# Feed-forward second product: pre-split operand sums kept in DRAM for all three windows, with a new feed pace and new engine placement for weight sums

A Trainium2 kernel in Tile, reviewed for correctness before it was run.

## The reference

~~~python
import math
import jax, jax.numpy as jnp
from jax import lax
import numpy as np
D_MODEL = 1024
BATCH = 1
SEQ = 1024
DEPTH = 1
PLE_DIM = 256
D_FF = 2816
EPS = 1e-6
GLA_HEADS = 4
GLA_DK = 128
GLA_DV = 256
GLA_LOWRANK = 16
GLA_TAU = 16.0
GLA_CHUNK = 64
DSA_HEADS = 8
DSA_LATENT = 128
IDX_HEADS = 8
IDX_DIM = 64
TOPK_MAX = 256
Q_BLOCK = 128
REL_BUCKETS = 32
REL_MAX_DIST = 128
IN_SIZES = (
    GLA_HEADS * GLA_DK,
    GLA_HEADS * GLA_DK,
    GLA_HEADS * GLA_DV,
    GLA_HEADS * GLA_DV,
    GLA_LOWRANK,
    DSA_HEADS * DSA_LATENT,
    DSA_LATENT,
    IDX_HEADS * IDX_DIM,
    IDX_DIM,
    IDX_HEADS,
    2 * D_MODEL,
)
D_IN = sum(IN_SIZES)
kernel_name = "gla_dsa_parallel_hybrid_macaron"
def rms_norm(x, g):
    xf = x.astype(jnp.float32)
    y = xf * lax.rsqrt(jnp.mean(xf * xf, axis=-1, keepdims=True) + EPS)
    return (y * g.astype(jnp.float32)).astype(x.dtype)
def swiglu(x, w_in, w_out):
    gate, up = jnp.split(x @ w_in, 2, axis=-1)
    return (jax.nn.silu(gate) * up) @ w_out
def t5_bucket(dist):
    max_exact = REL_BUCKETS // 2
    d = jnp.maximum(dist, 0)
    ratio = jnp.maximum(d, 1).astype(jnp.float32) / max_exact
    large = max_exact + (jnp.log(ratio) / math.log(REL_MAX_DIST / max_exact)
                         * (REL_BUCKETS - max_exact)).astype(jnp.int32)
    large = jnp.minimum(large, REL_BUCKETS - 1)
    return jnp.where(d < max_exact, d, large)
def gla_chunked(q, k, v, log_a):
    B, H, S, dk = q.shape
    dv = v.shape[-1]
    C = GLA_CHUNK
    N = S // C
    def to_chunks(t):
        return jnp.moveaxis(t.reshape(B, H, N, C, t.shape[-1]), 2, 0)
    causal = jnp.tril(jnp.ones((C, C), dtype=bool))[:, :, None]
    def step(state, inp):
        qi, ki, vi, gi = inp
        b = jnp.cumsum(gi.astype(jnp.float32), axis=2)
        o_inter = jnp.einsum('bhtd,bhde->bhte', qi * jnp.exp(b), state)
        diff = b[:, :, :, None, :] - b[:, :, None, :, :]
        decay = jnp.exp(jnp.where(causal, diff, -jnp.inf))
        scores = jnp.einsum('bhtd,bhsd,bhtsd->bhts', qi, ki, decay)
        o_intra = jnp.einsum('bhts,bhse->bhte', scores, vi)
        b_last = b[:, :, -1:, :]
        k_dec = ki * jnp.exp(b_last - b)
        new_state = (jnp.exp(b_last[:, :, 0, :])[..., None] * state
                     + jnp.einsum('bhsd,bhse->bhde', k_dec, vi))
        return new_state, o_inter + o_intra
    state0 = jnp.zeros((B, H, dk, dv), jnp.float32)
    _, out = lax.scan(step, state0, (to_chunks(q), to_chunks(k), to_chunks(v), to_chunks(log_a)))
    return jnp.moveaxis(out, 0, 2).reshape(B, H, S, dv)
def dsa_attention(q, c_kv, q_idx, k_idx, w_idx, rel_bias):
    B, S, H, dc = q.shape
    top_k = min(TOPK_MAX, S // 4)
    nb = S // Q_BLOCK
    key_pos = jnp.arange(S, dtype=jnp.int32)
    bidx = jnp.arange(B)[:, None, None]
    def blocks(t):
        return jnp.moveaxis(t.reshape(B, nb, Q_BLOCK, *t.shape[2:]), 1, 0)
    def one_block(args):
        blk, qb, qib, wb = args
        q_pos = blk * Q_BLOCK + jnp.arange(Q_BLOCK, dtype=jnp.int32)
        dots = jnp.einsum('bthd,bsd->bths', qib, k_idx).astype(jnp.float32) * (IDX_DIM ** -0.5)
        w = wb.astype(jnp.float32) * (IDX_HEADS ** -0.5)
        score = jnp.einsum('bths,bth->bts', jax.nn.relu(dots), w)
        causal = key_pos[None, :] <= q_pos[:, None]
        score = jnp.where(causal[None], score, -jnp.inf)
        _, sel = lax.top_k(score, top_k)
        valid = sel <= q_pos[None, :, None]
        kv_sel = c_kv[bidx, sel]
        bias = rel_bias[t5_bucket(q_pos[None, :, None] - sel)]
        logits = (jnp.einsum('bthc,btkc->bthk', qb, kv_sel).astype(jnp.float32) * (dc ** -0.5)
                  + jnp.moveaxis(bias, -1, 2).astype(jnp.float32))
        logits = jnp.where(valid[:, :, None, :], logits, -jnp.inf)
        probs = jax.nn.softmax(logits, axis=-1)
        return jnp.einsum('bthk,btkc->bthc', probs.astype(kv_sel.dtype), kv_sel)
    out = lax.map(one_block, (jnp.arange(nb, dtype=jnp.int32), blocks(q), blocks(q_idx), blocks(w_idx)))
    return jnp.moveaxis(out, 0, 1).reshape(B, S, H, dc)
def hybrid_mixer(u, w_in, alpha_w, alpha_b, gla_norm_g, gla_w_out, ckv_g, dsa_w_out, rel_bias, w_out):
    B, S, _ = u.shape
    split_pts = np.cumsum(IN_SIZES)[:-1].tolist()
    (gq, gk, gv, gr, ga, dq, dkv, iq, ik, iw, gates) = jnp.split(u @ w_in, split_pts, axis=-1)
    def heads(t, n):
        return t.reshape(B, S, n, -1).transpose(0, 2, 1, 3)
    log_a = jax.nn.log_sigmoid((ga @ alpha_w + alpha_b).astype(jnp.float32)) / GLA_TAU
    o = gla_chunked(heads(gq, GLA_HEADS) * (GLA_DK ** -0.5), heads(gk, GLA_HEADS),
                    heads(gv, GLA_HEADS), heads(log_a, GLA_HEADS))
    o = rms_norm(o, gla_norm_g.reshape(GLA_HEADS, 1, GLA_DV)).astype(u.dtype)
    o = o.transpose(0, 2, 1, 3).reshape(B, S, GLA_HEADS * GLA_DV) * jax.nn.silu(gr)
    y_gla = o @ gla_w_out
    c_kv = rms_norm(dkv, ckv_g)
    od = dsa_attention(dq.reshape(B, S, DSA_HEADS, DSA_LATENT), c_kv,
                       iq.reshape(B, S, IDX_HEADS, IDX_DIM), ik, iw, rel_bias)
    y_dsa = od.reshape(B, S, DSA_HEADS * DSA_LATENT) @ dsa_w_out
    g_gla, g_dsa = jnp.split(jax.nn.sigmoid(gates), 2, axis=-1)
    return (g_gla * y_gla + g_dsa * y_dsa) @ w_out
def setup_inputs(seed: int = 0) -> dict:
    key = jax.random.key(seed)
    ks = jax.random.split(key, 24)
    L, D, F = DEPTH, D_MODEL, D_FF
    def dense(k, shape, fan_in):
        return jax.random.normal(k, shape, jnp.float32) * (fan_in ** -0.5)
    def gain(k, shape):
        return 1.0 + 0.05 * jax.random.normal(k, shape, jnp.float32)
    return {
        "x": jax.random.normal(ks[0], (BATCH, SEQ, D), jnp.float32),
        "p": jax.random.normal(ks[1], (DEPTH, BATCH, SEQ, PLE_DIM), jnp.float32),
        "ffn1_norm": gain(ks[2], (L, D)),
        "ffn1_w_in": dense(ks[3], (L, D, 2 * F), D),
        "ffn1_w_out": dense(ks[4], (L, F, D), F),
        "mix_norm": gain(ks[5], (L, D)),
        "mix_w_in": dense(ks[6], (L, D, D_IN), D),
        "gla_alpha_w": dense(ks[7], (L, GLA_LOWRANK, GLA_HEADS * GLA_DK), GLA_LOWRANK),
        "gla_alpha_b": 0.1 * jax.random.normal(ks[8], (L, GLA_HEADS * GLA_DK), jnp.float32),
        "gla_out_norm": gain(ks[9], (L, GLA_HEADS * GLA_DV)),
        "gla_w_out": dense(ks[10], (L, GLA_HEADS * GLA_DV, D), GLA_HEADS * GLA_DV),
        "ckv_norm": gain(ks[11], (L, DSA_LATENT)),
        "dsa_w_out": dense(ks[12], (L, DSA_HEADS * DSA_LATENT, D), DSA_HEADS * DSA_LATENT),
        "rel_bias": 0.5 * jax.random.normal(ks[13], (REL_BUCKETS, DSA_HEADS), jnp.float32),
        "mix_w_out": dense(ks[14], (L, D, D), D),
        "ffn2_norm": gain(ks[15], (L, D)),
        "ffn2_w_in": dense(ks[16], (L, D, 2 * F), D),
        "ffn2_w_out": dense(ks[17], (L, F, D), F),
        "ple_norm": gain(ks[18], (L, D)),
        "ple_w_gate": dense(ks[19], (L, D, D), D),
        "ple_w_proj": dense(ks[20], (L, PLE_DIM, D), PLE_DIM),
        "final_norm": gain(ks[21], (D,)),
    }
def reference(x, p, ffn1_norm, ffn1_w_in, ffn1_w_out, mix_norm, mix_w_in, gla_alpha_w, gla_alpha_b,
              gla_out_norm, gla_w_out, ckv_norm, dsa_w_out, rel_bias, mix_w_out, ffn2_norm, ffn2_w_in,
              ffn2_w_out, ple_norm, ple_w_gate, ple_w_proj, final_norm):
    h = x
    for i in range(DEPTH):
        h = h + 0.5 * swiglu(rms_norm(h, ffn1_norm[i]), ffn1_w_in[i], ffn1_w_out[i])
        h = h + hybrid_mixer(rms_norm(h, mix_norm[i]), mix_w_in[i], gla_alpha_w[i], gla_alpha_b[i],
                             gla_out_norm[i], gla_w_out[i], ckv_norm[i], dsa_w_out[i], rel_bias,
                             mix_w_out[i])
        h = h + 0.5 * swiglu(rms_norm(h, ffn2_norm[i]), ffn2_w_in[i], ffn2_w_out[i])
        hn = rms_norm(h, ple_norm[i])
        h = h + jax.nn.sigmoid(hn @ ple_w_gate[i]) * (p[i] @ ple_w_proj[i])
    return rms_norm(h, final_norm)
_drawn_inputs = setup_inputs
def setup_inputs(seed=0):
    import zlib
    import numpy as np
    out = dict(_drawn_inputs(seed))
    spreads = {}
    factors = {'gla_alpha_b': 4.714,
     'gla_out_norm': 11.206,
     'ckv_norm': 8.0,
     'ffn2_norm': 3.299,
     'ple_norm': 55.328}
    for name, (base, spread) in spreads.items():
        noise = np.random.default_rng([zlib.crc32(name.encode()), seed]).standard_normal(out[name].shape)
        drawn = base * np.exp(spread * noise) if base else spread * noise
        out[name] = __import__('jax').numpy.asarray(drawn.astype(out[name].dtype))
    for name, factor in factors.items():
        out[name] = (out[name] * factor).astype(out[name].dtype)
    return out
~~~

## The kernel before

This version passed the check below.

Parts that the change does not touch are left out, as marked.

~~~python
import collections
import math
from contextlib import ExitStack
import numpy as np
import concourse.bass as bass
import concourse.tile as tile
from concourse import mybir
F32 = mybir.dt.float32
FR = mybir.dt.float32r
U8 = mybir.dt.uint8
I32 = mybir.dt.int32
AF = mybir.ActivationFunctionType
ALU = mybir.AluOpType
AX = mybir.AxisListType
NOSYNC = mybir.DependencyInfo(mybir.DependencyClass.NoSync, mybir.DependencyReason.DATA)
PSUM = bass.MemoryType.PSUM
DRAM = bass.MemoryType.DRAM
P = 128
T = 1024
KD = 8
NF = 22
KP = KD // 2
FP = NF // 2
WINDOWS = ((0, 4), (4, 8), (8, 11))
ORDER = (0, 1, 2, 3, 4, 5, 6, 7)
AHEAD = 4
EPS = 1e-6
TOPK_PACE = 7.0
LAT_SHARE = 0.99
H = 4
LEVELS = (1, 2, 4, 8, 16, 32, 64)
AH = 8
SCALE = 128.0 ** -0.5
LOW31 = 2 ** 31 - 1
TINY = 2.0 ** -126
SIGNED = 6
TOPK_ROUND = 5.0
FUTURE = -2.0e38
NEG = -1.0e30
SEVEN = (1, 5, 6, 3, 7, 2, 4)
BLOCKS = ((1, 1), (1, 2), (2, 1), (2, 2))
BANK = {1: 0, 6: 0, 7: 0, 4: 0, 5: 1, 3: 1, 2: 2}
G1, GM, G2, GP, GF, GO = (8 * i for i in range(6))
GAB, GCK, NG = 48, 52, 53
MISC, IQ, DKV, GQ, GK, GV, DQ, GR, GT = 0, 1, 5, 6, 10, 14, 22, 30, 38
def F(ap):
    return ap.bitcast(F32)
class Layer:
    def __init__(self, tc, a):
        self.tc, self.nc, self.a = tc, tc.nc, a
        self.pe = None
        self.te, self.ve, self.ac, self.pl = (_InOrder(tc, getattr(tc.nc, e)) for e in ("tensor", "vector", "scalar", "gpsimd"))
    def pool(self, name, bufs=1, side=None, space=None):
        kw = {}
        if space is not None:
            kw["space"] = space
        if space is not DRAM:
            kw["reuse_waits"] = "tile"
        if side is not None:
            kw["side"] = side
        cm = self.tc.tile_pool(name=name, bufs=bufs, **kw)
        return cm
    def unit(self, pool, tag, name, dtype=F32, bufs=None, shape=(P, T)):
        kw = {} if bufs is None else {"bufs": bufs}
        return pool.tile(list(shape), dtype, tag=tag, name=name, **kw)
    def banks(self, **tags):
        if self.pe is not None:
            self.pe.close()
        self.pe = ExitStack()
        self.pp = self.pe.enter_context(self.pool("ps" + "".join(tags), space=PSUM))
        self.tags = tags
        self.turn = {"d": 0, "s": 0}
    def psum(self, shape, dtype, tag=None, name=None):
        if tag in self.tags:
            return self.pp.tile(shape, dtype, tag=tag, name=name, bufs=self.tags[tag])
        more = {"d": "e", "s": "t"}[tag]
        own = {"d": 2, "s": 1}[tag]
        n = own + self.tags.get(more, 0)
        i = self.turn[tag]
        self.turn[tag] = (i + 1) % n
        if i < own:
            return self.pg.tile(shape, dtype, tag=tag, name=name, bufs=own)
        return self.pp.tile(shape, dtype, tag=more, name=name, bufs=self.tags[more])
    def raw(self, src, kt, small=None):
        if small is not None:
            raw = small.tile([P, kt * P], F32, tag="m", name="wr")
        else:
            raw = self.wp.tile([P, kt * P], F32, tag="wr", name="wr", bufs=4)
        self.nc.sync.dma_start(raw, src)
        return raw
    def weight(self, src, kt, small=None, ac=None, eng=None, raw=None):
# ... lines 92 to 94 left out
        if small is not None:
            wh, wl = (small.tile([P, kt * P], FR, tag="m", name=n) for n in ("wh", "wl"))
        else:
            wh, wl = (self.wp.tile([P, kt * P], FR, tag="w", name=n, bufs=5) for n in ("wh", "wl"))
        (ac or nc.scalar).activation(wh, raw, AF.Copy)
        (eng or self.weng).tensor_tensor(wl, raw, F(wh), op=ALU.subtract)
        return wh, wl
    def dense(self, src, kt, xs, w=None, halves=(0, 1), te=None, mid=None, order=None):
        te = te or self.nc.tensor
        wh, wl = w or self.weight(src, kt)
        ps = {h: self.psum([P, 512], F32, tag="d", name="pd") for h in halves}
        for i, k in enumerate(order or range(kt)):
            self.column(te, ps, (wh, wl), k, xs[k], i == 0, i == kt - 1)
            if mid is not None and i == kt - 3:
                next(mid, None)
        return [(slice(h * 512, h * 512 + 512), ps[h]) for h in halves]
    def column(self, te, ps, w, k, x, first, last):
        (wh, wl), (xh, xl) = w, x
        ks = slice(k * P, (k + 1) * P)
        for ww, moving in ((wh, (xh, xl)), (wl, (xh,))):
            for h in ps:
                for v in moving:
                    te.matmul(ps[h], ww[:, ks], v[:, h * 512:h * 512 + 512],
                              start=first and ww is wh and v is xh, stop=last and ww is wl)
    def split(self, src, pool, tag, gain=None, ac=None, eng=None):
        ac, eng = ac or self.nc.scalar, eng or self.nc.vector
        xh = pool.tile([P, T], FR, tag=tag, name="xh")
        xl = pool.tile([P, T], FR, tag=tag, name="xl")
        if gain is None:
            ac.activation(xh, src, AF.Copy)
            eng.tensor_tensor(xl, src, F(xh), op=ALU.subtract)
        else:
            g = self.gains[:, gain:gain + 1]
            ac.activation(xh, src, AF.Copy, scale=g)
            eng.scalar_tensor_tensor(xl, src, g, F(xh), op0=ALU.mult, op1=ALU.subtract)
        return xh, xl
    def rfactor(self, ss, n, out, direct=True, c0=0, c1=8):
        for _ in self.rsteps(ss, n, out, self.nc.tensor, direct, c0, c1):
            pass
    def rsteps(self, ss, n, out, te, direct=True, c0=0, c1=8):
        nc = self.nc
        nb = c1 - c0
        r = self.rp.tile([P, 8], F32, tag="r8", name="r8", bufs=2)[:, :nb]
# ... lines 138 to 155 left out
        rt = self.rp.tile([P, P], F32, tag="rt", name="rt", bufs=1)
        nc.vector.tensor_copy(rt[:nb, :], pt[:nb, :P])
        row = self.dr.tile([nb, P], F32, name="d_r")
# ... lines 159 to 161 left out
    def products(self, a, w, plain):
        jobs = [_Job(a[w + "i"][f], KP, f < plain) for f in range(NF)]
        for wi, (k0, k1) in enumerate(WINDOWS):
            jobs += [_Job(a[f"{w}o{wi}"][n], k1 - k0) for n in range(KP)]
        return jobs
    def start(self, jobs):
# ... lines 168 to 171 left out
    def load7(self):
        if self.loaded < len(self.jobs):
            j = self.jobs[self.loaded]
            self.loaded += 1
            for r, row in enumerate(((2, 1), (1, 1))):
                t = self.wp.tile([P, 1024], F32, tag="wr", name="wr", bufs=4)
# ... lines 178 to 181 left out
    def sums7(self, job, step, eng=None):
        if job >= len(self.jobs):
            return
        j = self.jobs[job]
        p, x, y, op = (
            (5, (2, 1), (2, 2), ALU.add), (6, 5, (1, 1), ALU.subtract),
            (3, (1, 2), 6, ALU.subtract), (7, (1, 1), (2, 1), ALU.subtract))[step]
        x, y = (j.blk[v] if isinstance(v, tuple) else j.w[v] for v in (x, y))
        if p != 7:
            j.w[p] = self.wsp.tile([P, 512], F32, tag="ws", name="ws")[:, :j.n]
        (eng or self.pl).tensor_tensor(j.w[p], x, y, op=op)
    def headrest(self, src, n):
        w = self.wp.tile([P, 2, 512], FR, tag="w", name="w", bufs=5)
        self.ac.activation(w[:, 0, :n], src, AF.Copy)
        self.ve.tensor_tensor(w[:, 1, :n], src, F(w[:, 0, :n]), op=ALU.subtract)
        return w
    def split7(self):
        job, q = self.next
        if job < len(self.jobs):
            j = self.jobs[job]
            self.ready.append(self.headrest(j.blk[BLOCKS[q]] if j.plain else j.w[SEVEN[q]], j.n))
            self.next = (job, q + 1) if q < (3 if j.plain else 6) else (job + 1, 0)
    def seven(self, job):
        j, ps = self.jobs[job], {}
        for q, p in enumerate(SEVEN):
            at = BANK[p]
            new = at not in ps
            if new:
                ps[at] = self.psum([P, 512], F32, tag="d", name="pd")
            w = self.ready.pop(0)
            for i in range(j.n // P):
                x = j.ops[p][i]
                for ww, half in ((0, 0), (0, 1), (1, 0)):
                    self.te.matmul(ps[at], w[:, ww, i * P:(i + 1) * P], x[:, half * 512:half * 512 + 512],
                                   start=new and i == 0 and ww == 0 and half == 0,
                                   stop=(i + 1) * P == j.n and ww == 1, skip_group_check=True)
            j.done(p, ps[at])
            self.split7()
            step = q - 3 if job == 0 else q
            if 0 <= step < 4:
                self.sums7(job + 1, step, self.ve if job in self.crowded else None)
            if step == 3:
                self.load7()
            for f in self.todo.pop((job, q), []):
                f()
            yield q
    def later(self, job, q, f):
        self.todo[job + q // 7, q % 7].append(f)
    def head(self, src, pool, tag, gain=None):
        o = pool.tile([P, T], FR, tag=tag, name="xo")
# ... lines 232 to 234 left out
            self.ac.activation(o[:, :512], src, AF.Copy, scale=gain)
        return o
    def rest(self, o, src, gain=None):
        if gain is None:
            self.ve.tensor_tensor(o[:, 512:], src, F(o[:, :512]), op=ALU.subtract)
        else:
            self.ve.scalar_tensor_tensor(o[:, 512:], src, gain, F(o[:, :512]), op0=ALU.mult, op1=ALU.subtract)
    def part(self, src, pool, tag):
        o = self.head(src, pool, tag)
        self.rest(o, src)
        return o
    def ffn(self, x, square, R, rs, gain2, d, keep, pool, hp, xa, follow, beside=None):
        nc = self.nc
        plain = sum(j.plain for j in self.jobs)
        lo, hi = slice(0, 512), slice(512, 1024)
        self.crowded = (NF - 1, NF)
        place = x.place
        def m(name="m"):
            return pool.tile([P, 512], F32, tag="m", name=name)
        if plain:
            for _ in range(4):
                self.split7()
            for j in range(KD):
                x.tile(j)
            for j in range(KD):
                square(j, x.hs[j])
            self.split7()
            self.split7()
            self.load7()
            x.sums(5)
            x.scaled()
            self.split7()
            self.split7()
            self.load7()
        ops = [{p: [None] * (k1 - k0) for p in SEVEN} for k0, k1 in WINDOWS]
        H = [None] * KD
        hid, ts, sp = d["hid"], d["ts"], d["sp"]
        def source(p, j):
            t, h = {1: (hid[2 * j], lo), 2: (hid[2 * j + 1], lo), 3: (hid[2 * j + 1], hi), 5: (ts[2 * j], lo),
                    4: (ts[2 * j], hi), 6: (ts[2 * j + 1], lo), 7: (ts[2 * j + 1], hi)}[p]
            return t[:, h]
        def feed(wi):
            k0, k1 = WINDOWS[wi]
            todo = [(p, i) for p in SEVEN for i in range(k1 - k0)]
            n, asked = len(todo), []
            def ask():
                while todo and len(asked) < 6:
                    p, i = todo.pop(0)
                    t = None
                    if wi or p not in (5, 6):
                        t = m("b")
                        nc.sync.dma_start(t, source(p, k0 + i))
                    asked.append((t, p, i))
            ask()
            yield 0
            for c in range(n):
                ask()
                t, p, i = asked.pop(0)
                if t is None:
                    pl, tag = place(p)
                    ops[wi][p][i] = o = pl.tile([P, T], FR, tag=tag, name="xo")
                    nc.sync.dma_start(F(o), sp[2 * i + p - 5])
                else:
                    ops[wi][p][i] = self.part(t, *place(p))
                yield c + 1
        def bring(n):
            for j in (2 * n, 2 * n + 1):
                H[j] = hp.tile([P, T], F32, tag="h", name="hr")
                nc.sync.dma_start(H[j], (keep or self.a["xT"])[j])
        us = {}
        def sums(f):
            b1, b2 = us.pop(f - 1), us.pop(f)
            def apart(p, src):
                if f < 2 * WINDOWS[0][1]:
                    xh, xl = (pool.tile([P, 512], FR, tag="m", name="m") for _ in range(2))
                    self.ac.activation(xh, src, AF.Copy)
                    self.ve.tensor_tensor(xl, src, F(xh), op=ALU.subtract)
                    for h, t in ((lo, xh), (hi, xl)):
                        nc.sync.dma_start(sp[f - 1 + p - 5][:, h], F(t))
            ta, tb = (hp.tile([P, T], F32, tag="h", name="ts") for _ in range(2))
            self.later(f + 1, 2, lambda: (
                self.ve.tensor_tensor(ta[:, lo], b1[:, hi], b1[:, lo], op=ALU.subtract),
                self.pl.tensor_tensor(tb[:, hi], b2[:, hi], b1[:, hi], op=ALU.subtract)))
            self.later(f + 1, 4, lambda: self.ve.tensor_tensor(tb[:, lo], b2[:, hi], ta[:, lo], op=ALU.subtract))
            self.later(f + 1, 5, lambda: (
                self.pl.tensor_tensor(ta[:, hi], b2[:, lo], tb[:, lo], op=ALU.subtract),
                nc.sync.dma_start(ts[f - 1], ta), nc.sync.dma_start(ts[f], tb)))
            self.later(f + 1, 3, lambda: apart(5, ta[:, lo]))
            self.later(f + 1, 5, lambda: apart(6, tb[:, lo]))
        def hidden(f):
            g = pool.tile([P, T], F32, tag="t", name="g")
            u = us[f] = (hp if f or plain else pool).tile([P, T], F32, tag="h" if f or plain else "t", name="u")
            tt = self.ve.tensor_tensor
            def times_r(t, h):
                (self.ve if f in self.crowded else self.pl).tensor_tensor(t, t, R[:, h], op=ALU.mult)
            def final(A):
                self.ve.scalar_tensor_tensor(u[:, lo], A, 0.5, g[:, lo], op0=ALU.mult, op1=ALU.mult)
                nc.sync.dma_start(hid[f], u)
                if f % 2:
                    sums(f)
            def done(p, ps):
                if p in (1, 5, 6):
                    t, h = {1: (g, lo), 5: (u, hi), 6: (g, hi)}[p]
                    self.ac.activation(t[:, h], ps, AF.Copy)
# ... lines 339 to 342 left out
                elif p == 4:
                    self.ve.scalar_tensor_tensor(u[:, hi], u[:, hi], 0.5, g[:, hi], op0=ALU.mult, op1=ALU.mult)
                    self.ac.activation(g[:, lo], g[:, lo], AF.Silu)
                    times_r(g[:, lo], lo)
                    self.later(f + 1, 1, lambda: final(ps))
                else:
                    h = lo if p == 2 else hi
# ... lines 350 to 359 left out
            held = []
            return done if f or plain else first
        def added(n, begin):
            def done(p, ps):
                i, h = {1: (0, lo), 5: (1, hi), 6: (0, hi), 3: (0, hi), 7: (1, hi), 2: (0, lo), 4: (1, lo)}[p]
                if begin and p == 1:
                    for x in (2 * n, 2 * n + 1):
                        H[x] = hp.tile([P, T], F32, tag="h", name="hr")
                t = H[2 * n + i][:, h]
                if begin and p in (1, 5, 6, 4):
                    self.ac.activation(t, ps, AF.Copy)
                else:
                    self.ve.tensor_tensor(t, t, ps, op=ALU.add)
            return done
        def late(x, h):
            t = m()
            nc.sync.dma_start(t, (keep or self.a["xT"])[x][:, h])
            self.later(NF + 2, 2 * x + (h is hi), lambda: self.ve.tensor_tensor(H[x][:, h], H[x][:, h], t, op=ALU.add))
        for f in range(plain, NF):
            self.jobs[f].ops = x.xs
        for wi in range(len(WINDOWS)):
            for n in range(KP):
                j = self.jobs[NF + wi * KP + n]
                j.ops, j.done = ops[wi], added(n, wi == 0 and n == 0)
        pps, ws = [], []
        def matmuls(f, kp, i, a, h, first, last):
            w, o, ps = ws[f][2 * a + i], x.alone[2 * kp + i, h], pps[f][a, h]
            ks = slice(kp * P, (kp + 1) * P)
            for ww, v in ((0, 0), (0, 512), (1, 0)):
                self.te.matmul(ps, w[:, ww, ks], o[:, v:v + 512], start=first and ww == 0 and v == 0,
                               stop=last and ww == 1)
        def evacuate(f):
            g = pool.tile([P, T], F32, tag="t", name="g")
            u = us[f] = (pool.tile([P, T], F32, tag="t", name="u") if f + 1 < plain else
                         hp.tile([P, T], F32, tag="h", name="u"))
# ... lines 395 to 402 left out
        if plain:
            pps.append({(a, h): self.psum([P, 512], F32, tag="d", name="pd") for a in range(2) for h in (0, 512)})
            ws.append([self.ready.pop(0) for _ in BLOCKS])
            for kp in range(KP):
                for a, i in ((a, i) for a in range(2) for i in range(2)) if kp == KP - 1 else \
                        ((a, i) for i in range(2) for a in range(2)):
                    for h in (0, 512):
                        matmuls(0, kp, i, a, h, kp == 0 and i == 0, kp == KP - 1 and i == 1)
            pps.append({})
            ws.append([self.ready.pop(0) for _ in BLOCKS])
            for a, h in ((0, 0), (0, 512), (1, 0), (1, 512)):
# ... lines 414 to 421 left out
                for kp in range(KP):
                    for i in range(2):
                        matmuls(1, kp, i, a, h, kp == 0 and i == 0, kp == KP - 1 and i == 1)
            self.sums7(plain, 0, self.ve)
            self.split7()
# ... lines 427 to 432 left out
            self.split7()
            self.later(plain, 1, lambda: evacuate(1))
            self.later(plain, 0, lambda: x.sums(4))
            for q in (1, 2):
                self.later(plain, q, lambda q=q: x.rests(4, (2 * q - 2, 2 * q - 1)))
        else:
            end = KD - 1
            self.later(0, 0, lambda: (x.tile(end, (0,)), x.bare(7, (KP - 1,))))
            self.later(0, 1, lambda: (x.heads(7), x.rests(7), x.tile(end, (1,))))
            self.later(0, 2, lambda: (next(rs), x.bare(4, (KP - 1,)), x.heads(4)))
            self.later(0, 3, lambda: x.rests(4))
        feeds, made, turn = None, 0, 0
        follow, raws, xn = list(follow), [], None
        for job in range(plain, len(self.jobs)):
            if job < NF:
                self.jobs[job].done = hidden(job)
            out = job - NF
            last = job == len(self.jobs) - 1
            if out + 1 in (0, KP, 2 * KP):
                wi = (out + 1) // KP
                made, turn = 0, 0
                total, freed = 7 * (WINDOWS[wi][1] - WINDOWS[wi][0]), self.jobs[job].n // P
            if out == 2 * KP:
                square, Rn, rsn = self.squares(pool)
                xn = [None] * KD
            def take(*js):
                for j in js:
                    xn[j] = self.split(H[j], xa, "x", gain2 + j, self.ac, self.ve)
            for q in self.seven(job):
                if feeds is not None and out + 1 not in (-1, KP - 1, 2 * KP - 1):
                    turn += 1
                    while made < min(total, -(-total * turn // 13), freed * turn):
                        made = next(feeds)
                    if made == total:
                        feeds = None
                if out + 2 in (0, KP, 2 * KP) and q == 5:
                    feeds = feed((out + 2) // KP)
                    next(feeds)
                if 0 <= out < KP - 1 and q == 2:
                    bring(out + 1)
                if out == 1 and q in (3, 5):
                    for h in (lo, hi):
                        late(q // 4, h)
                if out > 2 * KP and q in (2, 4):
                    j = 2 * (out - 2 * KP - 1) + (q == 4)
                    square(j, H[j])
                    if j < 2:
                        take(j)
                if last:
                    if q < len(follow):
                        raws.append(self.raw(follow[q], KD))
                    if q in (4, 6) and raws:
                        self.first.append(self.weight(None, KD, ac=self.ac, eng=self.ve, raw=raws.pop(0)))
                    take(*{0: (2,), 3: (3, 4), 5: (5,), 6: (6, 7)}.get(q, ()))
                    if q == 2 and beside is not None:
                        beside()
        for j in (KD - 2, KD - 1):
            square(j, H[j])
        return H, xn, Rn, rsn
    def squares(self, tpool):
        ss = self.unit(self.rp, "ss", "ss", bufs=1)
        R = self.unit(self.rp, "R", "R", bufs=1)
# ... lines 495 to 499 left out
                self.ac.activation(sq, h, AF.Square)
                self.ve.tensor_tensor(ss, ss, sq, op=ALU.add)
        return square, R, self.rsteps(ss, T, R, self.te)
    def run(self):
        tc, nc, a = self.tc, self.nc, self.a
        es = ExitStack()
        cp = es.enter_context(self.pool("const"))
        self.rp = cp
        self.pg = es.enter_context(self.pool("psg", space=PSUM))
        self.dr = dr = es.enter_context(self.pool("dr", space=DRAM))
        self.weng = nc.vector
        d = {}
        for nm, n in (("h", 8), ("q", 4), ("k", 4), ("v", 8), ("sgr", 8), ("dq", 8), ("gate", 16),
                      ("og", 16), ("od", 16), ("hid", NF), ("h2", KD)):
            d[nm] = [dr.tile([P, T], F32, name=f"d_{nm}{i}") for i in range(n)]
        d["sp"] = [dr.tile([P, T], F32, name=f"d_sp{i}") for i in range(2 * KP)]
        d["ts"] = [dr.tile([P, T], F32, name=f"d_ts{i}") for i in range(NF)]
        d["dkv"] = dr.tile([P, T], F32, name="d_dkv")
        d["bias"] = dr.tile([P, AH, 256], F32, name="d_bias")
        d["rel"] = dr.tile([AH, 384], F32, name="d_rel")
        self.banks(e=5)
        ew = ExitStack()
        self.wp = ew.enter_context(self.pool("w1", side="right"))
        ex = ExitStack()
        xp = ex.enter_context(self.pool("x", bufs=16, side="right"))
        ef = ExitStack()
        hp = _Tagged(ef.enter_context(self.pool("h1")), {"h": 8})
        fp = self.wsp = _Tagged(ef.enter_context(self.pool("f1")), {"xb": 12, "t": 3, "m": 7, "ws": 3})
        self.gains = cp.tile([P, NG], F32, name="gains")
        nc.sync.dma_start(self.gains, a["gains"])
        self.first = []
# ... lines 531 to 537 left out
        self.ident = cp.tile([P, P], F32, name="ident")
        nc.sync.dma_start(self.ident, a["consts"][:, 0:128])
        self.ones = cp.tile([P, P], F32, name="ones")
        nc.vector.memset(self.ones, 1.0)
        self.mhalf = cp.tile([P, 16], F32, name="mhalf")
        nc.vector.memset(self.mhalf, -0.5)
        x = _Operands(self, hs, G1, True, lambda p: (xp, "x") if p < 5 else (fp, "xb"))
        hs, xs, R, rs = self.ffn(x, *self.squares(fp), GM, d, None, fp, hp, xp, (a["wm"][MISC], a["wm"][IQ]))
        for j in range(KD):
# ... lines 547 to 573 left out
        fp = None
        x = _Operands(self, hs, G2, False, lambda p: (yp, "x") if p in (1, 2, 3, 5) else (fp, "xb"))
        square, R, rs = self.squares(mg)
        self.wsp = _Halves(mg)
# ... lines 578 to 596 left out
        def embedding():
            for j in range(2):
                pj = self.unit(fp, "t", "pj")
                nc.sync.dma_start(pj, a["pT"][j])
                pxs.append(self.split(pj, fp, "xb"))
        hs, xs, R, rs = self.ffn(x, square, R, rs, GP, d, d["h2"], fp, hp, yp, (a["wpg"][0], a["wpg"][1]), embedding)
        ss = self.unit(fp, "xb", "ss")
        Rf = self.unit(fp, "xb", "Rf")
        for half in range(2):
            cs = slice(half * 512, half * 512 + 512)
            def gate(n):
                return self.dense(a["wpg"][n], KD, xs, halves=(half,))[0][1]
# ... lines 609 to 652 left out
    def weave(self, first, second, share):
        c1 = c2 = 0.0
        while True:
            if c2 * share <= c1 * (1 - share):
                got = next(second, None)
                if got is not None:
                    c2 += got
                    continue
# ... lines 661 to 667 left out
    def mixer_in(self, xs, R, d, mk, mv):
# ... lines 669 to 671 left out
        cm = mk.tile([P, P], F32, name="cm")
        nc.sync.dma_start(cm, a["consts"][:, 256:384])
        self.m1 = mk.tile([P, 256], F32, name="m1")
# ... lines 675 to 685 left out
        self.misc = misc = mi.tile([P, T], F32, name="misc")
        for hs, pm in first[0]:
            nc.vector.tensor_tensor(misc[:, hs], pm, R[:, hs], op=ALU.mult)
        zero = mv.tile([P, T], F32, tag="ev", name="zero", bufs=2)
        nc.vector.memset(zero, 0.0)
        kst = mx.tile([P, T], FR, name="kst")
        kz0 = mx.tile([P, T], FR, name="kz0")
        kz1 = mx.tile([P, T], FR, name="kz1")
        klo = mx.tile([P, T], FR, tag="rl", name="klo", bufs=2)
        lo, hi = slice(0, 64), slice(64, 128)
        nc.scalar.activation(kst[lo], misc[lo], AF.Copy)
        nc.scalar.activation(kz0[lo], misc[lo], AF.Copy)
        nc.scalar.activation(kz0[hi], zero[hi], AF.Copy)
        nc.scalar.activation(kz1[lo], zero[lo], AF.Copy)
        nc.vector.tensor_tensor(klo[lo], misc[lo], F(kst[lo]), op=ALU.subtract)
        nc.sync.dma_start(F(kst[hi]), F(klo[lo]))
        nc.sync.dma_start(F(kz1[hi]), F(kz0[lo]))
        iw = mx.tile([P, 8, 8], F32, name="iw")
        sc = [None, None] + [mk.tile([P, (b + 1) * P], F32, name=f"sc{b}") for b in range(2, 8)]
        self.sc = sc
        def index_query(n):
            q = mv.tile([P, T], F32, tag="ev", name="iq", bufs=2)
            for hs, pq in proj(IQ + n) if n else first[1]:
                nc.vector.tensor_tensor(q[:, hs], pq, R[:, hs], op=ALU.mult)
            qh = [mx.tile([P, T], FR, tag="qh", name="qh", bufs=4) for _ in range(2)]
            ql = mx.tile([P, T], FR, tag="ql", name="ql", bufs=2)
            nc.scalar.activation(qh[0][lo], q[lo], AF.Copy)
            nc.scalar.activation(qh[1][hi], q[hi], AF.Copy)
            nc.vector.tensor_tensor(ql[lo], q[lo], F(qh[0][lo]), op=ALU.subtract)
            nc.vector.tensor_tensor(ql[hi], q[hi], F(qh[1][hi]), op=ALU.subtract)
            nc.sync.dma_start(F(qh[0][hi]), F(qh[0][lo]))
            nc.sync.dma_start(F(qh[1][lo]), F(qh[1][hi]))
            return qh, ql
        def index_score(n, qh, ql):
            for b in range(2, 8):
                nk = (b + 1) * P
                bs = slice(b * P, (b + 1) * P)
                for i in range(2):
                    h = 2 * n + i
                    cols = [(c, min(c + 512, nk)) for c in range(0, nk, 512)]
                    if b == 4:
                        cols = [(0, 384), (384, 640)]
# ... lines 728 to 732 left out
                    r = mx.tile([P, T], F32, tag="rl", name="relu", bufs=2)
# ... lines 734 to 751 left out
        dkv = mv.tile([P, T], F32, tag="ev", name="dkv", bufs=2)
# ... lines 753 to 767 left out
        for t, _ in enumerate(self.project(todo, xs, R, mv)):
            while spent < TOPK_PACE * (t + 1):
                got = next(rounds, None)
                if got is None:
                    break
                spent += got
            if t < 24 and t % 6 == 5:
                while next(gla):
                    pass
        for _ in rounds:
            pass
        eg.close()
    def topk(self, sc, cm, mv):
# ... lines 781 to 783 left out
        def small(name, dtype=F32):
            return mv.tile([P, 6], dtype, name=f"k_{name}")
# ... lines 786 to 788 left out
        junk = [mv.tile([P, T], U8, name=f"k_junk{i}") for i in range(2)]
# ... lines 790 to 797 left out
        def count(bit, signed):
            blocks = by_sign if signed else range(2, SIGNED)
            c = slice(blocks[0] - 2, blocks[-1] - 1)
            if bit < 31:
                ve.tensor_scalar(cand[:, c], key[:, c], 1 << bit, None, op0=ALU.bitwise_or)
                ve.tensor_tensor(ti[:, c], cand[:, c], flip[:, c], op=ALU.bitwise_xor)
            for b in blocks:
                x, n = slice(b - 2, b - 1), (b + 1) * P
                if signed:
                    nc.scalar.activation(junk[1][:, :n], sc[b], AF.Sign, bias=t[:, x], accum_out=s[:, x])
# ... lines 808 to 810 left out
        def update(bit, signed):
            c = slice(SIGNED - 2, 6) if signed else slice(0, SIGNED - 2)
            ve.tensor_tensor(t[:, c], s[:, c], thr[:, c], op=ALU.is_ge)
            ve.tensor_scalar(inc[:, c], t[:, c], -2.0 ** 31 if bit == 31 else 2.0 ** bit, None, op0=ALU.mult)
# ... lines 815 to 821 left out
        for bit in range(31, -1, -1):
# ... lines 823 to 827 left out
            yield TOPK_ROUND
        c = slice(SIGNED - 2, 6)
        nc.vector.tensor_scalar(flip[:, c], flip[:, c], -2 ** 31, None, op0=ALU.bitwise_xor)
        junk = junk[0]
# ... lines 832 to 849 left out
        for b in bl:
            n, c = (b + 1) * P, slice(b - 2, b - 1)
            nc.vector.tensor_scalar(junk[:, :n], sc[b], nx[:, c], None, op0=ALU.is_ge, op1=ALU.add,
                                    accum_out=s[:, c])
# ... lines 854 to 856 left out
        for b in bl:
            n, c = (b + 1) * P, slice(b - 2, b - 1)
            le = junk[:, :n]
            eq, cum = (mv.tile([P, T], F32, tag="ev", name=nm, bufs=2)[:, :n] for nm in ("eq", "cum"))
# ... lines 861 to 864 left out
            nc.vector.scalar_tensor_tensor(eq, cum, need[:, c], eq, op0=ALU.is_le, op1=ALU.mult)
            nc.vector.tensor_tensor(eq, le, eq, op=ALU.subtract)
            nc.vector.tensor_scalar(sc[b], eq, NEG, None, op0=ALU.mult)
            yield n / 150
    def project(self, todo, xs, R, mv):
        nc = self.nc
        for w, dst, kind in todo:
            z = mv.tile([P, T], F32, tag="ev", name="z", bufs=2)
            for hs, pz in self.dense(self.a["wm"][w], KD, xs):
                if kind == "q":
                    nc.vector.scalar_tensor_tensor(z[:, hs], pz, SCALE, R[:, hs], op0=ALU.mult, op1=ALU.mult)
                else:
                    nc.vector.tensor_tensor(z[:, hs], pz, R[:, hs], op=ALU.mult)
            if kind is not None and kind != "q":
                nc.scalar.activation(z, z, kind)
            nc.sync.dma_start(dst, z)
            yield 10.4
    def gla(self, d, gp):
        nc, a = self.nc, self.a
        c8 = "p (c t) -> p c t"
        lm = gp.tile([P, len(LEVELS), 64], U8, name="lm")
        lf = gp.tile([P, len(LEVELS) * 64], F32, tag="A", name="lf", bufs=1)
        nc.sync.dma_start(lf, a["consts"][:, 1024:])
        nc.vector.tensor_copy(lm, lf.rearrange("p (l t) -> p l t", t=64))
        aw = gp.tile([P, H * P], F32, name="aw")
        nc.sync.dma_start(aw, a["alpha_w"])
        BUFS = {"e": 3, "X": 2, "o": 2}
        def u(tag, shape=(P, T), dtype=F32):
            return gp.tile(list(shape), dtype, tag=tag, name=f"g_{tag}", bufs=BUFS.get(tag, 1))
        def quarters(n=P):
            for g in range(2):
                yield slice(g * 4, g * 4 + 4), self.psum([P, 4, n], F32, tag="s", name="pq"), range(4 * g, 4 * g + 4)
        for h in range(H):
            q, k = u("q"), u("k")
# ... lines 899 to 901 left out
            for g in range(2):
                gs = slice(g * 512, g * 512 + 512)
                pz = self.psum([P, 512], F32, tag="s", name="pz")
                nc.tensor.matmul(pz, aw[:, h * P:(h + 1) * P], self.misc[:, gs], start=True, stop=True)
# ... lines 906 to 908 left out
            nc.scalar.activation(e, e, AF.Ln, bias=self.ones[:, 0:1])
            nc.vector.scalar_tensor_tensor(z, z, 0.0, e, op0=ALU.min, op1=ALU.subtract)
            b = u("b")
            for c in range(8):
                cs = slice(c * P, (c + 1) * P)
                nc.vector.tensor_tensor_scan(b[:, cs], self.ones, z[:, cs], 0.0, op0=ALU.mult, op1=ALU.add)
            yield 1.7
            V = u("V", shape=(P, 8, 256))
# ... lines 917 to 924 left out
            A = u("A", shape=(P, 8, P))
# ... lines 926 to 931 left out
            for li, m in enumerate(LEVELS):
                nn = T // (2 * m)
                v3 = lambda t: t.rearrange("p (n j) -> p n j", j=2 * m)
                E, X = u("e"), u("X")
# ... lines 936 to 954 left out
            dec = gp.tile([P, 8], F32, tag="dec", name="dec", bufs=2)
# ... lines 956 to 970 left out
            S = u("S", shape=(P, 8, 256))
# ... lines 972 to 1015 left out
    def latent(self, d, mk, at):
        nc, a = self.nc, self.a
        BUFS = {"l": 5, "pt": 4, "q": 4, "ct": 2}
        def u(tag, shape=(P, T), dtype=F32):
            return at.tile(list(shape), dtype, tag=tag, name=f"a_{tag}", bufs=BUFS.get(tag, 1))
# ... lines 1021 to 1024 left out
        J = u("l")[:, :P]
# ... lines 1026 to 1031 left out
        X = u("pt", shape=(P, 4, 256))
# ... lines 1033 to 1052 left out
        ckh = at.tile([P, 8, P], FR, name="ckh")
        ckl = at.tile([P, 8, P], FR, name="ckl")
# ... lines 1055 to 1063 left out
        for pair in range(AH // 2):
            qs = []
            bias = at.tile([P, 2, 256], F32, tag="bias", name="bias", bufs=2)
# ... lines 1067 to 1071 left out
            for b in range(8):
# ... lines 1073 to 1076 left out
                for i in range(2):
# ... lines 1078 to 1087 left out
                    nm = at.tile([P, 256], F32, tag="nm", name="nm", bufs=4)
# ... lines 1089 to 1092 left out
                    st = at.tile([P, 6], F32, tag="st", name="st", bufs=4)
# ... lines 1094 to 1135 left out
                oh = at.tile([P, 256], FR, tag="oh", name="oh", bufs=2)
                ol = at.tile([P, 256], FR, tag="ol", name="ol", bufs=2)
# ... lines 1138 to 1144 left out
    def reload(self, src, pool):
        nc = self.nc
        xs = []
        for j in range(KD):
            xh = pool.tile([P, T], FR, tag="x", name="xh")
            xl = pool.tile([P, T], FR, tag="x", name="xl")
# ... lines 1151 to 1154 left out
    def mixer_out(self, d, mg, xp, yp, hp, x, square, begin):
# ... lines 1156 to 1158 left out
        for n in range(KD):
            g = mg.tile([P, T], F32, tag="t", name="g")
            nc.sync.dma_start(g, d["gate"][n])
            y = hp.tile([P, T], F32, tag="h", name=f"y{n}")
# ... lines 1163 to 1166 left out
        for n in range(KD):
            g = mg.tile([P, T], F32, tag="t", name="g")
# ... lines 1169 to 1175 left out
        for n in range(KD):
# ... lines 1177 to 1180 left out
            h = hs[n] = hp.tile([P, T], F32, tag="h", name=f"hm{n}")
# ... lines 1182 to 1193 left out
            x.tile(n)
# ... lines 1195 to 1201 left out
class _InOrder:
    def __init__(self, tc, eng):
        self.tc, self.eng, self.last = tc, eng, None
    def __getattr__(self, name):
        def call(*args, **kw):
            ins = getattr(self.eng, name)(*args, **kw)
            if self.last is not None:
                self.tc.add_manual_dep(ins.ins, self.last, NOSYNC, reason="program order")
# ... lines 1210 to 1215 left out
class _Halves:
    def __init__(self, pool):
        self.pool, self.half = pool, None
    def tile(self, shape, dtype, tag, name):
        if self.half is None:
            t = self.pool.tile([P, T], dtype, tag="t", name=name)
# ... lines 1222 to 1269 left out
class _Tagged:
    def __init__(self, pool, bufs):
        self.p, self.b = pool, bufs
    def tile(self, shape, dtype, tag=None, name=None, bufs=None):
        return self.p.tile(shape, dtype, tag=tag, name=name, bufs=bufs or self.b.get(tag, 1))
# ... lines 1275 to 1333 left out
def kernel(**inputs):
# ... lines 1335 to 1338 left out
    aps = {n: nc.dram_tensor(n, v.shape, mybir.dt.from_np(v.dtype), kind="ExternalInput").ap()
           for n, v in arrays.items()}
    aps["out"] = nc.dram_tensor("out", (KD, P, T), F32, kind="ExternalOutput").ap()
# ... lines 1342 to 1347 left out
~~~

## The change

The seven-product feed-forward already stores two of the operand sums (products 5 and 6) as ready head and rest halves in DRAM, but only for the first window. This version does so for every pair of hidden tiles except the last. In all windows those operands then arrive by one DMA instead of a load, an activation and a subtraction. The pace of the feed now counts only operands that still need splitting, and raw sums that nobody reads are no longer written. Weight sums in the jobs where a feed runs go to the vector engine.

~~~diff
--- before.py
+++ after.py
@@ -246,9 +246,9 @@
     def ffn(self, x, square, R, rs, gain2, d, keep, pool, hp, xa, follow, beside=None):
         nc = self.nc
         plain = sum(j.plain for j in self.jobs)
         lo, hi = slice(0, 512), slice(512, 1024)
-        self.crowded = (NF - 1, NF)
+        self.crowded = [NF + w * KP - i for w in range(len(WINDOWS)) for i in (1, 0)]
         place = x.place
         def m(name="m"):
             return pool.tile([P, 512], F32, tag="m", name=name)
         if plain:
@@ -268,21 +268,28 @@
             self.load7()
         ops = [{p: [None] * (k1 - k0) for p in SEVEN} for k0, k1 in WINDOWS]
         H = [None] * KD
         hid, ts, sp = d["hid"], d["ts"], d["sp"]
+        def apart(p, j):
+            return p in (5, 6) and j < FP - 1
         def source(p, j):
             t, h = {1: (hid[2 * j], lo), 2: (hid[2 * j + 1], lo), 3: (hid[2 * j + 1], hi), 5: (ts[2 * j], lo),
                     4: (ts[2 * j], hi), 6: (ts[2 * j + 1], lo), 7: (ts[2 * j + 1], hi)}[p]
             return t[:, h]
+        def dues(wi):
+            k0, k1 = WINDOWS[wi]
+            split = [not apart(p, j) for p in SEVEN for j in range(k0, k1)]
+            n = sum(split)
+            return [sum(sum(split[:c + 1]) <= min(n, -(-n * t // 12)) for c in range(len(split))) for t in range(14)]
         def feed(wi):
             k0, k1 = WINDOWS[wi]
             todo = [(p, i) for p in SEVEN for i in range(k1 - k0)]
             n, asked = len(todo), []
             def ask():
                 while todo and len(asked) < 6:
                     p, i = todo.pop(0)
                     t = None
-                    if wi or p not in (5, 6):
+                    if not apart(p, k0 + i):
                         t = m("b")
                         nc.sync.dma_start(t, source(p, k0 + i))
                     asked.append((t, p, i))
             ask()
@@ -292,9 +299,9 @@
                 t, p, i = asked.pop(0)
                 if t is None:
                     pl, tag = place(p)
                     ops[wi][p][i] = o = pl.tile([P, T], FR, tag=tag, name="xo")
-                    nc.sync.dma_start(F(o), sp[2 * i + p - 5])
+                    nc.sync.dma_start(F(o), sp[2 * (k0 + i) + p - 5])
                 else:
                     ops[wi][p][i] = self.part(t, *place(p))
                 yield c + 1
         def bring(n):
@@ -303,25 +310,25 @@
                 nc.sync.dma_start(H[j], (keep or self.a["xT"])[j])
         us = {}
         def sums(f):
             b1, b2 = us.pop(f - 1), us.pop(f)
-            def apart(p, src):
-                if f < 2 * WINDOWS[0][1]:
+            def store(p, src):
+                if apart(p, f // 2):
                     xh, xl = (pool.tile([P, 512], FR, tag="m", name="m") for _ in range(2))
                     self.ac.activation(xh, src, AF.Copy)
                     self.ve.tensor_tensor(xl, src, F(xh), op=ALU.subtract)
                     for h, t in ((lo, xh), (hi, xl)):
-                        nc.sync.dma_start(sp[f - 1 + p - 5][:, h], F(t))
+                        nc.sync.dma_start(sp[2 * (f // 2) + p - 5][:, h], F(t))
             ta, tb = (hp.tile([P, T], F32, tag="h", name="ts") for _ in range(2))
             self.later(f + 1, 2, lambda: (
                 self.ve.tensor_tensor(ta[:, lo], b1[:, hi], b1[:, lo], op=ALU.subtract),
                 self.pl.tensor_tensor(tb[:, hi], b2[:, hi], b1[:, hi], op=ALU.subtract)))
+            part = hi if apart(5, f // 2) else slice(0, T)
+            self.later(f + 1, 3, lambda: store(5, ta[:, lo]))
             self.later(f + 1, 4, lambda: self.ve.tensor_tensor(tb[:, lo], b2[:, hi], ta[:, lo], op=ALU.subtract))
             self.later(f + 1, 5, lambda: (
-                self.pl.tensor_tensor(ta[:, hi], b2[:, lo], tb[:, lo], op=ALU.subtract),
-                nc.sync.dma_start(ts[f - 1], ta), nc.sync.dma_start(ts[f], tb)))
-            self.later(f + 1, 3, lambda: apart(5, ta[:, lo]))
-            self.later(f + 1, 5, lambda: apart(6, tb[:, lo]))
+                self.pl.tensor_tensor(ta[:, hi], b2[:, lo], tb[:, lo], op=ALU.subtract), store(6, tb[:, lo]),
+                nc.sync.dma_start(ts[f - 1][:, part], ta[:, part]), nc.sync.dma_start(ts[f][:, part], tb[:, part])))
         def hidden(f):
             g = pool.tile([P, T], F32, tag="t", name="g")
             u = us[f] = (hp if f or plain else pool).tile([P, T], F32, tag="h" if f or plain else "t", name="u")
             tt = self.ve.tensor_tensor
@@ -451,8 +458,9 @@
             if out + 1 in (0, KP, 2 * KP):
                 wi = (out + 1) // KP
                 made, turn = 0, 0
                 total, freed = 7 * (WINDOWS[wi][1] - WINDOWS[wi][0]), self.jobs[job].n // P
+                due = dues(wi)
             if out == 2 * KP:
                 square, Rn, rsn = self.squares(pool)
                 xn = [None] * KD
             def take(*js):
@@ -460,9 +468,9 @@
                     xn[j] = self.split(H[j], xa, "x", gain2 + j, self.ac, self.ve)
             for q in self.seven(job):
                 if feeds is not None and out + 1 not in (-1, KP - 1, 2 * KP - 1):
                     turn += 1
-                    while made < min(total, -(-total * turn // 13), freed * turn):
+                    while made < min(total, due[turn], freed * turn):
                         made = next(feeds)
                     if made == total:
                         feeds = None
                 if out + 2 in (0, KP, 2 * KP) and q == 5:
@@ -511,9 +519,9 @@
         d = {}
         for nm, n in (("h", 8), ("q", 4), ("k", 4), ("v", 8), ("sgr", 8), ("dq", 8), ("gate", 16),
                       ("og", 16), ("od", 16), ("hid", NF), ("h2", KD)):
             d[nm] = [dr.tile([P, T], F32, name=f"d_{nm}{i}") for i in range(n)]
-        d["sp"] = [dr.tile([P, T], F32, name=f"d_sp{i}") for i in range(2 * KP)]
+        d["sp"] = [dr.tile([P, T], F32, name=f"d_sp{i}") for i in range(2 * (FP - 1))]
         d["ts"] = [dr.tile([P, T], F32, name=f"d_ts{i}") for i in range(NF)]
         d["dkv"] = dr.tile([P, T], F32, name="d_dkv")
         d["bias"] = dr.tile([P, AH, 256], F32, name="d_bias")
         d["rel"] = dr.tile([AH, 384], F32, name="d_rel")
~~~

## The check

The check is the build for the chip, then a run in the instruction-level simulator with its race detector on. The run must end, and the outputs must be finite and agree with the reference within bounds. The ways it can end:

A. it passes
B. a data race: two accesses to the same memory (SBUF, PSUM or DRAM) that nothing orders, a PSUM bank conflict among them
C. a semaphore race: a wait that different increments can meet, or an increment or clear that is not ordered with a wait and can change what the wait sees
D. deadlock or hang: instructions wait on each other for ever, whether the build finds the cycle, the simulator stops, or the run times out
E. NaN or inf turns up in an output or on the way
F. wrong values: finite, but they differ from the reference by more than the check allows
G. a read of memory that was never written or still holds another tile's data, or an access out of bounds
H. the build refuses the kernel: no space, an operand or instruction that the hardware rules do not allow, or a check of the builder such as low-precision accumulation
I. the chip stops the program with an error

## The review, before the run

**DRAM scratch `sp`: indices.** The writer uses `sp[2 * (f // 2) + p - 5]` with f odd. The reader uses `sp[2 * (k0 + i) + p - 5]`. Both name pair j, and `apart` limits j to 0..9, so indices run 0..19 against `2 * (FP - 1)` = 20 tiles. The writer fills both column halves (`(lo, xh), (hi, xl)`) and the reader takes the whole tile. The last write is traced at job 20, and window 2's feed starts at job 28. Tile orders DRAM write and read, as it already did for window 0.

**DRAM scratch `ts`: unwritten halves.** For j < 10 only `hi` is stored. `source` reads `lo` only for products 5 and 6, and `if not apart(p, k0 + i)` skips those. Products 4 and 7 read `hi`. For j = 10, `part` is `slice(0, T)` and all four halves exist. No unwritten byte is read.

**Feed pace and operand slots; this deserves the least trust.** Operands fill 16 + 12 slots, and a new tile needs an old one whose product is already traced. Made counts per turn are `min(total, due[turn], freed * turn)` with freed = 4.
- Windows 0 and 1 have n = 20. `due` is 2, 12, 13, 15, 17, 18, 20 for turns 1 to 7. The cap of 4·turn cuts this to 2, 8, 12, 15, and so on. Eight tiles at turn 2 are the groups for products 1 and 5, both finished.
- Window 2 has groups of 3 and n = 17. `due` is 2, 5, 9, 10, 12, 13, 14. Finished groups allow 3, 6, 9, 12, so it never runs ahead, although the cap of 4·turn alone would have let it.
- `due[12]` equals total in each window, so `feeds` becomes None at turn 12 and `due[13]` is never exceeded.

**Operands made in time.** Product q of the next job is traced after turn 7 + q. Windows 0 and 1 need 4(q + 1): 20 are made by turn 7, which covers q up to 4. Product q = 5 needs 24 at turn 12, where 28 exist. Window 2 needs 18 at turn 12 and has 21. No `None` operand reaches a matmul.

**Tag `m`, 7 slots in the first call.** Stores now run up to job 20, at q = 3 and 5, with two tiles each; their DMAs out precede later allocations in program order. The feed begins at job 20 after the q = 5 callbacks, because `seven` runs them before its yield. `asked` holds at most 6, now some of them without a tile. The four `late` tiles are consumed by job 24, q = 3, before feed 1 begins at q = 5. Every allocation needs only releases traced before it, so no slot cycle appears.

**Tag `h`.** No new tiles. The stores add readers of `ta` and `tb` no later than (f + 1, 5), where the DMAs already read them.

**Callback order.** `ta[:, lo]` is written at step 2 and stored at 3. `tb[:, lo]` is written at 4 and stored at 5. The tuple calls `store(6, ...)` before the `ts` DMAs, and `part` is bound before its lambda is created.

**`crowded`.** It becomes 21, 22, 25, 26, 29, 30. Only the engine of `sums7` changes there; `times_r` sees f ≤ 21 as before. The vector engine stays in program order, and each wait of a sum is on a load, split or sum traced earlier. Jobs 21 and 22 already ran this way.

**Engine rules and numerics.** The head and rest are the same copy and subtraction as in `self.part`, made earlier. The F(o) DMA into an FR tile is window 0's path. PSUM use, shapes and SBUF pool sizes are unchanged. Names resolve: `apart` is now at `ffn` level, and `due` is set at job 21 before its first use.

The remaining doubt lies in left-out code: the second call's `m` count and other holders of `m`.

Chances: A 90, B 2, C 1, D 3, E 0.5, F 1.5, G 1, H 0.8, I 0.2.

Forecast: A.

## The result

The version passed the check. It also gave the right result on a Trainium2 chip.

## Which parts matter

Each of these was run through the same check:

- the change without its part at lines 284 to 296 (from `if wi or p not in (5, 6):`) of the kernel before: produced NaN or inf ("NonfiniteError: d_ts8_209 has 65536 nan elements, 100%")

## Why

The change rests on a contract between writer and reader over the DRAM tiles `ts` and `sp`. Both sides now ask one function, `return p in (5, 6) and j < FP - 1`.

**The halves of `ts`.** For pairs 0 to 9 the writer stores only the upper half: `part = hi if apart(5, f // 2) else slice(0, T)`. `source` reads a lower half of `ts` only for products 5 and 6. The reader skips exactly those with `if not apart(p, k0 + i):`. Products 4 and 7 read upper halves, and pair 10 is written whole.

The run with a part left out decides this place. It kept `if wi or p not in (5, 6):` and the old `sp` index, while the writer was already new. Window 0 still took products 5 and 6 from `sp`. The first lower half of `ts` it asked for was product 5 of window 1, `i` = 0, so j = 4 and `ts[2 * j]` is `ts[8]`. The tool named `d_ts8_209` with 65536 nan elements, 100 percent, and 128 × 512 is 65536. Neither call of `ffn` ever writes that half, so no older value could stand in.

**The index of `sp`.** The writer uses `2 * (f // 2) + p - 5`, the reader `2 * (k0 + i) + p - 5`. With j from 0 to 9 both run over 0 to 19, and 20 tiles exist. Keeping only the old index `2 * i` would make windows 1 and 2 read the operands of window 0 and pairs 0 and 1: in range, written, finite and wrong. That slip alone was not run.

**Order in DRAM.** The last store to `sp` is traced in job 20 (f = 19, callbacks at `f + 1`). The store and the later load name the same `sp` tile, so Tile's dependency tracking orders them, as it already did for window 0.

**The feed.** `due` follows only operands that need splitting, so it jumps over the ready ones. In windows 0 and 1 it would reach 12 at turn 2, when only products 1 and 5 have been traced and eight old operands can be free. `freed * turn` holds it to 8. In window 2 `due` itself gives 2, 5, 9, 10. Had the cap alone ruled there, turn 1 would make three operands of product 1 and one of product 5, before product 5 of the job is traced. A wait on a release that the code traces later could then close a cycle; this was not run.

On the other side, product `q` of the next job needs its operands after turn 7 + `q`. Windows 0 and 1 have 20 at turn 7 and all 28 at turn 12. Window 2 has 14 and then all 21.

**Tag `m`.** Pair 10 is left out of the stores. Its callbacks fall in job 22, while the feed still takes tiles of tag `m`, of which the first call has seven; by the counts above three loads would be outstanding when the callbacks of `q == 3` run and none at `q == 5`. The last stores, in job 20, are traced before `feeds` is created at `q == 5`.

The evidence does not settle how narrow the slot margins are, what the second call's `m` count is, or whether the new `crowded` list matters for correctness. No run isolates these.

## On a chip

For the DRAM stores to `sp` and `ts` and the later loads, the Trainium skill's page "DMA: Bandwidth & Descriptors" says that only the completion semaphore orders such a pair. For this version the run on a Trainium2 chip gave the right result, which speaks for that order. Nothing shown tells whether the change made the kernel faster.

## The review in hindsight

The forecast was right. The deciding step was the paragraph on the unwritten halves of `ts`. It matched `part` in the writer against the halves that `source` can name, and against the skip `if not apart(p, k0 + i)`. The run with that skip left out fails exactly there, on a lower half of `ts` that nobody writes.

The review gave its least trust to the feed pace instead. That was a fair choice, since the cap and `due` must both hold, and its numbers for each turn come out the same on a recount. No run shown tests that place.

Two explanations were thinner than they could be. "Finished groups allow 3, 6, 9, 12" counts the new groups of window 2, while the finished products of window 1 free four operands each; the bound is on the safe side, but the reason was not spelled out. For tag `m` the review noted that stores run up to job 20, but did not say that `j < FP - 1` is what keeps pair 10's stores out of job 22, where the feed still takes `m` tiles.

## What to carry to other kernels

When a change stops writing part of a scratch buffer, list every read of that part and check that the condition that skips the write and the one that skips the read are the same, over every window and not only the first. Here a reader left at the old condition met a half tile of NaN at the first pair of the second window. Use one predicate for both sides, and take indices from the global pair number where a loop runs over windows.
